# A change to a kernel

A Trainium2 kernel in Tile. Each change is traced through the code before it is run; then its result is given, and at the end why.

## The inputs

From the reference program:

~~~python
D_MODEL = 1024
BATCH = 1
SEQ = 512
DEPTH = 2
DEC_BATCH = 1
DEC_SEQ = 512
PAST_LEN = 128
RET_WIDTH = D_MODEL // 2
RET_HEADS = 4
RET_HEAD_DIM = RET_WIDTH // RET_HEADS
HY_WIDTH = D_MODEL // 4
POOL_WIDTH = D_MODEL // 4
POOL_GROUPS = 4
POOL_GROUP_DIM = POOL_WIDTH // POOL_GROUPS
POOL_WINDOWS = (2, 4, 8, 16)
IN_WIDTH = 4 * RET_WIDTH + 3 * HY_WIDTH + POOL_WIDTH
CHUNK = 128
ROPE_THETA = 10000.0
HY_ORDER = 2
HY_EMB_BANDS = 16
HY_EMB_DIM = 1 + 2 * HY_EMB_BANDS
HY_FILTER_HIDDEN = 64
HY_MIN_DECAY = math.log(1e-2) / 1.5
HY_MAX_DECAY = math.log(1e-2) / 0.3
D_FF = 2816
PLE_DIM = 256
EPS = 1e-6
kernel_name = "hybrid_retention_hyena_pool_encoder"
~~~

The reference program's inputs, by name, type and shape:

~~~text
x_prompt: float32 [1, 512, 1024]
x_sample: float32 [1, 512, 1024]
p_prompt: float32 [2, 1, 512, 256]
p_sample: float32 [2, 1, 512, 256]
norm_mix: float32 [2, 1024]
w_in: float32 [2, 1024, 3072]
ret_decay_fwd: float32 [2, 4]
ret_decay_bwd: float32 [2, 4]
ret_gn: float32 [2, 512]
hy_short_conv: float32 [2, 3, 768]
hy_w1: float32 [2, 33, 64]
hy_b1: float32 [2, 64]
hy_freq: float32 [2, 64]
hy_w2: float32 [2, 64, 64]
hy_b2: float32 [2, 64]
hy_w3: float32 [2, 64, 1024]
hy_bias: float32 [2, 2, 256]
pool_w: float32 [2, 4, 64, 64]
pool_scale: float32 [2, 256]
w_out: float32 [2, 1024, 1024]
norm_ffn: float32 [2, 1024]
ffn_w_up: float32 [2, 1024, 5632]
ffn_conv: float32 [2, 3, 2816]
ffn_w_down: float32 [2, 2816, 1024]
ple_w: float32 [2, 256, 1024]
ple_gate_w: float32 [2, 1024, 1024]
ple_norm: float32 [2, 1024]
norm_final: float32 [1024]
~~~

## The kernel

This version passes the check below. Parts that the changes do not touch are left out, as marked.

~~~python
from contextlib import ExitStack
import numpy as np
import concourse.bass as bass
import concourse.tile as tile
from concourse import mybir
from concourse._compat import with_exitstack
F32 = mybir.dt.float32
F16 = mybir.dt.float16
I32 = mybir.dt.int32
ACTF = mybir.ActivationFunctionType
ALU = mybir.AluOpType
PSUM = bass.MemoryType.PSUM
DRAM = bass.MemoryType.DRAM
T = 512
DM = 1024
NB = DM // 128
DEPTH = 2
# ... lines 18 to 24 stand in the diff
QS = 8.0
PS = 8.0
# ... lines 27 to 73 stand in the diff
        return (eng or self.nc.vector).tensor_tensor(out=out, in0=in0, in1=in1, op=op)
    def ts(self, out, in0, s1, s2=None, op0=ALU.mult, op1=None, eng=None):
# ... lines 76 to 86 stand in the diff
            self.tt(lo, src, hi, ALU.subtract)
        else:
            self.stt(lo, src, scale, hi, ALU.mult, ALU.subtract)
# ... lines 90 to 115 stand in the diff
        for i, kb in enumerate(order):
            first, last = i == 0, i == len(order) - 1
            x = xs[kb]
# ... lines 119 to 122 left out
        self.nc.tensor.matmul(out, lh, rh, start=first, stop=False)
        self.nc.tensor.matmul(out, lh, rl, start=False, stop=False)
        self.nc.tensor.matmul(out, ll, rh, start=False, stop=last)
    def rsqrt(self, src, n, scale):
        st = lambda dt, nm: self.sp.tile([128, 16], dt, tag="st", name=nm)[:, :n]
        nh, y, t, sh = st(F32, "nh"), st(I32, "y"), st(F32, "t"), st(I32, "sh")
        self.ts(t, src, scale, EPS, ALU.mult, ALU.add)
        self.ts(nh, t, -0.5)
        self.ts(sh, t.bitcast(I32), 1, None, ALU.logical_shift_right)
        self.ts(y, sh, -1.0, float(0x5F3759DF), ALU.mult, ALU.add)
        yf = y.bitcast(F32)
        for _ in range(3):
            self.tt(t, yf, yf, ALU.mult)
# ... lines 136 to 184 stand in the diff
            self.ts(f[:, 84:86], v[:, V_PSC:V_PSC + 2], MIXS)
            self.ts(f[:, 86:90], v[:, V_GN:V_GN + 4], MIXS / (PS * VS))
            self.vec.append(v)
            self.hcw.append(f[:, 0:18])
            self.fcw.append(f[:, 18:84])
# ... lines 190 to 197 stand in the diff
        ax, y, s, z, p = st("ax"), st("yy"), st("ss"), st("zz"), st("pp")
        self.ts(ax, x, -1.0)
        self.tt(ax, ax, x, ALU.min)
        self.act(y, ax, ACTF.Exp)
        self.ts(z, y, 2.0, None, ALU.add)
        self.nc.vector.reciprocal(out=z, in_=z)
        self.tt(s, y, z, ALU.mult)
        self.tt(z, s, s, ALU.mult)
        nc_ = [2.0 / (2 * k + 1) for k in range(9)]
        self.ts(p, z, nc_[8], nc_[7], ALU.mult, ALU.add)
        for k in range(6, -1, -1):
            self.tt(p, p, z, ALU.mult)
            self.ts(p, p, nc_[k], None, ALU.add)
# ... lines 211 to 232 stand in the diff
        c1 = 6.28125
        c2 = float(np.float32(2 * np.pi - c1))
# ... lines 235 to 243 left out
    def filter_thread(self, l, ev):
        nc, io = self.nc, self.io
# ... lines 246 to 250 left out
        for o in range(2):
            w = self.g(name="w3")
            self.load(w[0:64, :], io["w3"][l][:, o * T:(o + 1) * T])
            w3.append(w)
# ... lines 255 to 279 stand in the diff
                hf = self.g([128, 2, HYW], name="hfb")
                self.tt(hf, p.rearrange("p (d c) -> p d c", d=2), decb, ALU.mult)
                if j == 0:
                    nc.vector.memset(hf[0:1, 1, :], 0.0)
# ... lines 284 to 301 stand in the diff
            for dst, X, op in ((sa, S, ALU.add), (sb, S, ALU.subtract), (da, D, ALU.add), (db, D, ALU.subtract)):
                t = self.g(name="fold")
# ... lines 304 to 307 left out
        nc.vector.tensor_copy(sa1[0:1, :], sb[0][0:1, :])
        nc.vector.tensor_copy(sb[0][0:1, :], fl(S[0])[0:1, :])
# ... lines 310 to 319 stand in the diff
            kt = self.g(name="khat")
# ... lines 321 to 333 stand in the diff
        self.act(c, p, ACTF.Copy, scale=w[:, n + j:n + j + 1])
        self.stt(c[:, 1:T], p[:, 0:T - 1], w[:, j:j + 1], c[:, 1:T])
        self.stt(c[:, 0:T - 1], p[:, 1:T], w[:, 2 * n + j:2 * n + j + 1], c[:, 0:T - 1])
        return c
    def fold(self, c):
        ab = self.g([128, 2, 256], name="ab")
# ... lines 340 to 346 left out
        for kb in range(2):
# ... lines 348 to 357 left out
    def spectrum(self, u, o, pr):
# ... lines 359 to 361 left out
        for cs in range(2):
            ab = (par + cs) % 2
# ... lines 364 to 367 left out
        kr = self.kr[pr][:, o * HYW:(o + 1) * HYW]
        kd = self.kd[pr][:, o * HYW:(o + 1) * HYW]
        bc = lambda a: a.rearrange("p (o c) -> p o c", o=1).to_broadcast([128, 2, HYW])
        t1 = self.g([128, 2, HYW], name="t1")
        t2 = self.g([128, 2, HYW], name="t2")
# ... lines 373 to 383 left out
    def inverse(self, y, cb):
# ... lines 385 to 396 left out
        self.act(qs, p[:, 1], scale=1.0 / 512)
        out = self.g(name="yv")
# ... lines 399 to 405 stand in the diff
            self.load(f, self.io["dft_f"][i])
            self.fwd.append(f)
        for i in range(4):
            f = self.g([128, 2, 2, 256], F16, name="inv")
            self.load(f, self.io["dft_i"][i])
            self.inv.append(f)
    def pooling(self, p, b, rc):
        nc = self.nc
        gq = nc.gpsimd
# ... lines 415 to 445 left out
    def values(self, l, hf, h, s, tp, out):
# ... lines 447 to 449 left out
        for i in range(2):
            tok = slice((tp * 2 + i) * 128, (tp * 2 + i + 1) * 128)
# ... lines 452 to 455 left out
        mu = self.sp.tile([128, 16], F32, tag="st", name="mu")[:, 0:4]
# ... lines 457 to 463 left out
    def norm_steps(self, acc, scale, out):
        nc = self.nc
        cs = self.bank(name="cs")
# ... lines 467 to 482 stand in the diff
            self.stt(t, x[m], gain[:, m:m + 1], out[0], ALU.mult, ALU.mult)
            hm = self.g([128, 2, T], F16, name="h")
# ... lines 485 to 493 stand in the diff
        self.split(out[:, 0], out[:, 1], q, self.pscale[l][:, b:b + 1])
# ... lines 495 to 513 stand in the diff
                yield evs[4:6]
            ab = []
            for cb in range(2):
                z = self.inverse(y, cb)
                if o == 0:
                    self.tt(z, z, hy[2 + cb], ALU.mult)
                    ab.append(self.fold(z))
                else:
                    mx = self.g([128, 2, T], F16, name="mixh")
# ... lines 523 to 532 stand in the diff
            kk = slice(kb * 128, (kb + 1) * 128)
            k, q = qk["k"], qk["q"]
            self.pass3(p, k[:, 0, kk], k[:, 1, kk], q[:, 0], q[:, 1], True, True)
            t = self.g(name="st")
            self.stt(t, p, PS / (QS * QS * 128.0 ** 0.5), dec[:, (3 - kb) * 128:(3 - kb) * 128 + T], ALU.mult, ALU.mult)
# ... lines 538 to 544 stand in the diff
            j = (kb % 2) * 2 + hd % 2
            self.pass3(p, vt[:, 0, j], vt[:, 1, j], pt[kb][:, 0], pt[kb][:, 1], kb == 0, kb == 3)
        sq = self.g(name="sq")
# ... lines 548 to 583 stand in the diff
                if name[0] == "v":
                    if name[2] == "0":
                        v.append([])
                        for tp in range(2):
                            self.values(l, int(name[1]), h, s, tp, v[-1])
                            yield 5.2, 0.0
# ... lines 590 to 602 stand in the diff
                        pw = self.g(name="poolw")
                        self.load(pw[:, 0:256], io["poolw"][l])
# ... lines 605 to 610 left out
                elif name[0] == "q":
                    qk = {"q": self.rotate(p)}
# ... lines 613 to 616 left out
                else:
# ... lines 618 to 621 left out
                    dec = self.dp.tile([128, 896], F32, tag="dec", name="dec")
                    nc.sync.dma_start(out=dec, in_=self.ddec[l, hd])
                    yield 5.15, 0.0
                    done.append(Event())
# ... lines 626 to 631 stand in the diff
            for m in range(NB):
                t = self.g(name="x")
                self.load(t, src[s, m])
                p = self._proj(l, f"o{m}", mix, s)
# ... lines 636 to 681 stand in the diff
                w = self.weight(l, f"p{m // 4}", s)[:, :, (m % 4) * 256:(m % 4 + 1) * 256]
                p = self.bank(name="pe")
# ... lines 684 to 686 left out
                acc = self.sumsq(acc, t)
                e.append(t)
                yield 1.3, 0.0
            ev = Event()
            self.spawn(self.ple_thread(e, acc, vec, ev))
            acc = None
            for m in range(NB):
# ... lines 694 to 697 left out
                if m == 0:
                    yield [ev]
                self.tt(sg, sg, e[m], ALU.mult, nc.gpsimd)
# ... lines 701 to 717 stand in the diff
            self.stt(e[m], e[m], vec[:, V_PLE + m:V_PLE + m + 1], out[0], ALU.mult, ALU.mult)
        yield 0.0, 1.0
        ev.set()
    def spawn(self, gen):
        t = Thread(gen, len(self.threads))
        t.ready = self.clock
        self.threads.append(t)
        return t
    def schedule(self, mains):
        for t in mains:
            t.main = True
        while True:
            live = [t for t in self.threads if not t.over]
# ... lines 731 to 733 left out
            for t in live:
                if t.wait is not None:
                    if any(e.time is None for e in t.wait):
                        continue
                    t.ready = max([t.ready] + [e.time for e in t.wait])
                    t.wait = None
                if t is mains[0] and not mains[1].over and self.pos[0] - self.pos[1] >= LAG:
                    continue
                able.append(t)
            now = [t for t in able if t.ready <= self.clock + 0.05]
# ... lines 744 to 750 stand in the diff
    def _proj(self, l, nm, h, s, n=8):
        p = self.bank(name=nm)
# ... lines 753 to 771 stand in the diff
        self.owner = None
    def set(self, time=None):
        self.time = Thread.now if time is None else time
class Thread:
# ... lines 776 to 781 stand in the diff
            r = next(self.gen)
        except StopIteration:
            self.over = True
            return
        if isinstance(r, list):
            self.wait = list(r)
        else:
            k.clock += r[0]
            self.ready = k.clock + r[1]
# ... lines 791 to 797 stand in the diff
    lo = (a - hi.astype(np.float64)).astype(np.float16)
    return hi, lo
def tables():
# ... lines 801 to 803 left out
    half = 64
    inv = f4(10000.0) ** (-np.arange(half, dtype=f4) / f4(half))
# ... lines 806 to 827 left out
    dec = np.exp(-(tl * deltas[None, :]).astype(np.float64)).astype(f4)[order]
# ... lines 829 to 834 left out
        for cs in range(2):
# ... lines 836 to 849 left out
    mats = []
    for kind, pr in (("r", 0), ("r", 1), ("n", 0), ("r", 2), ("r", 3), ("i", 0), ("i", 1), ("i", 2), ("i", 3)):
# ... lines 852 to 861 left out
def pack(inp, depth=DEPTH):
# ... lines 863 to 874 left out
    for l in range(depth):
# ... lines 876 to 888 left out
            put(l, f"g{h}", wi[:, 1536 + h * 128:1664 + h * 128])
        for m in range(NB):
# ... lines 891 to 897 stand in the diff
            put(l, f"fu{j}", a["ffn_w_up"][l][:, DFF + j * 128:DFF + (j + 1) * 128])
    out["w"] = w.reshape(depth * NT, 128, 1024)
    col = lambda v: v.reshape(-1, 128).T
    vec = np.zeros((depth, 128, V_END), f4)
# ... lines 902 to 925 left out
def kernel(**inputs):
# ... lines 927 to 929 left out
    arrays, io = {}, {}
    for name, v in pack(inputs).items():
        arrays[f"in_{name}"] = v
        io[name] = nc.dram_tensor(f"in_{name}", v.shape, mybir.dt.from_np(v.dtype), kind="ExternalInput").ap()
# ... lines 934 to 939 left out
~~~

## The check

Each version is built for the chip and then run in the instruction-level simulator with its race detector on. The run must end, and the outputs must be finite and agree with the reference within bounds. A version can fail by a data race, a semaphore race, a deadlock, NaN or inf, wrong values, a read of memory that it has not written, or a refusal by the build. The simulator fills memory that was never written with NaN and refuses most reads of bytes that still belong to an earlier tile. Tile gives a tile its slot at its first write; tiles of one tag take their slots in the order in which the code first writes them, while other ready work may be reordered; a deadlock over slots is found when the kernel is built. The race detector takes semaphore waits and drains, with what follows from them, as order. Queue order serves between TensorE's matmuls and transposes, except in the row-tile case below; on another engine it does not order a compute instruction's write after an earlier compute instruction's read, whatever the distance. It also counts as data races, when nothing orders them, two engines on one PSUM bank and 32-partition quadrant, reads included; two matmuls from different row tiles of one tiling mode into one bank and quadrant; and two Pool instructions in which different Q7 cores both read or both write the same 16 partitions, the cores being counted from each operand's start partition. A wait on an engine's compute instruction covers its earlier compute instructions. Most reads of SBUF or PSUM bytes last written under another tensor's name are refused, padding included.

## Change 1, to the kernel above

~~~diff
--- before.py
+++ after.py
@@ -18,7 +18,7 @@
 HEADS = 4
 DFF = 2816
 NPAIR = DFF // 128
-THIRDS = [(0, 8), (8, 15), (15, 22)]
+PARTS = [(0, 6), (6, 12), (12, 17), (17, 22)]
 HYW = 256
 EPS = 1e-6
 WS = 64.0
@@ -27,47 +27,87 @@
 VS = 4.0
 MIXS = 16.0
 FFS = 8.0
-LAG = 3
-AHEAD = 2
+RS = 64.0
+LAG = 5
+PLAIN = 2
+LAT = {
+    "cs": (0.9, 8.0),
+    "h": (0.0, 8.0),
+    "pool": (0.0, 11.0),
+    "fold": (0.0, 6.0),
+    "tok": (0.9, 4.0),
+    "spec": (0, 10.0),
+    "inv": (0, 8.0),
+    "qk": (0.0, 5.0),
+    "pt": (2.6, 8.0),
+    "ov": (2.6, 3.0),
+    "mixr": (0.0, 3.5),
+    "x": (0, 3.0),
+    "act": (0, 2.5),
+    "xs": (0.0, 1.0),
+    "e": (0.0, 3.0),
+    "xf": (0.0, 4.0),
+}
+AHEAD = 21.0
+WBUFS = 9
 V_NMIX, V_NFFN, V_PLE, V_GN, V_HYC, V_FC, V_PSC, V_LGF, V_LGB, V_END = 0, 8, 16, 24, 28, 46, 112, 114, 118, 122
 def tile_order():
-    names = ["hy0", "hy1", "hy2", "hy3", "pl0", "pl1", "hy4", "hy5", "v00", "v01", "v10", "v11"]
-    for h in range(HEADS):
-        names += [f"q{h}", f"k{h}", f"g{h}"]
+    names = ["v00", "v01", "v10", "v11"]
+    for h, more in enumerate((["hy0", "hy1", "hy2", "hy3"], ["hy4", "hy5", "pl0"], ["pl1"], [])):
+        names += [f"q{h}", f"k{h}", f"g{h}"] + more
     names += [f"o{m}" for m in range(NB)]
-    for t, (a, b) in enumerate(THIRDS):
-        for j in range(a, b):
-            names += [f"fg{j}", f"fu{j}"]
-        names += [f"d{t}_{m}" for m in range(NB)]
-    names += ["p0", "p1"]
-    names += [f"s{m}" for m in range(NB)]
-    return names
-TILES = tile_order()
+    for j in range(PLAIN):
+        names += [f"fg{j}", f"fu{j}"]
+    tiles, steps = list(names), list(names)
+    for j in range(PLAIN, NPAIR):
+        tiles += [f"fg{j}", f"fu{j}"]
+        seven = [f"f{j}.{q}" for q in range(7)]
+        if j == PLAIN:
+            steps += seven
+        else:
+            last = steps.pop(cut)
+            steps[cut:cut] = [seven[0], last, seven[1], seven[2]]
+            steps += seven[3:]
+        cut = len(steps) - 1
+        for t, (a, b) in enumerate(PARTS):
+            if j == b - 1:
+                ds = [f"d{t}_{m}" for m in range(NB)]
+                tiles += ds
+                steps += ds
+    more = ["p0", "p1"] + [f"s{m}" for m in range(NB)]
+    return tiles + more, steps + more
+def step_time(name):
+    if "." in name:
+        return 2.58
+    if name[0] == "d":
+        a, b = PARTS[int(name[1])]
+        return 1.29 * (b - a)
+    return 10.3
+TILES, STEPS = tile_order()
 TILE_AT = {n: i for i, n in enumerate(TILES)}
-NT = len(TILES)
+STEP_AT = {n: i for i, n in enumerate(STEPS)}
+NT, NS = len(TILES), len(STEPS)
 class Trunk:
     def __init__(self, ctx, tc, io, dbg=None, depth=DEPTH):
         self.tc, self.nc, self.io, self.dbg, self.depth = tc, tc.nc, io, dbg or {}, depth
         pool = lambda name, bufs, **k: ctx.enter_context(tc.tile_pool(name=name, bufs=bufs, **k))
         self.cp = pool("const", 1)
-        self.wr = pool("wraw", 3)
-        self.wp = pool("wsplit", LAG + AHEAD + 2)
-        self.gp = pool("gen", 70)
+        self.wr = pool("wraw", 4)
+        self.wp = pool("wsplit", WBUFS)
+        self.gp = pool("gen", 64)
         self.pp = pool("pad", 4)
         self.dp = pool("decay", 2)
         self.sp = pool("stat", 12)
         self.ps = pool("psum", 8, space=PSUM)
         self.dr = pool("dram", 1, space=DRAM)
         self.wt = {}
-        self.wnext = 0
-        self.last_act = None
+        self.plan_weights()
     def g(self, shape=(128, T), dt=F32, name="g"):
         return self.gp.tile(list(shape), dt, tag="g", name=name)
     def bank(self, shape=(128, T), dt=F32, name="ps"):
         return self.ps.tile(list(shape), dt, tag="ps", name=name)
     def act(self, out, in_, func=ACTF.Copy, **k):
-        self.last_act = self.nc.scalar.activation(out=out, in_=in_, func=func, **k)
-        return self.last_act
+        return self.nc.scalar.activation(out=out, in_=in_, func=func, **k)
     def stt(self, out, in0, scalar, in1, op0=ALU.mult, op1=ALU.add):
         return self.nc.vector.scalar_tensor_tensor(out=out, in0=in0, scalar=scalar, in1=in1, op0=op0, op1=op1)
     def tt(self, out, in0, in1, op, eng=None):
@@ -76,11 +116,9 @@
         k = {} if op1 is None else {"op1": op1}
         return (eng or self.nc.vector).tensor_scalar(out=out, in0=in0, scalar1=s1, scalar2=s2, op0=op0, **k)
     def load(self, out, in_):
-        if self.last_act is None:
-            self.nc.sync.dma_start(out=out, in_=in_)
-        else:
-            with self.tc.issue_after(self.last_act.ins if hasattr(self.last_act, "ins") else self.last_act):
-                self.nc.scalar.dma_start(out=out, in_=in_)
+        self.nc.sync.dma_start(out=out, in_=in_)
+    def store(self, out, in_):
+        self.nc.scalar.dma_start(out=out, in_=in_)
     def split(self, hi, lo, src, scale=1.0):
         self.act(hi, src, scale=scale)
         if isinstance(scale, float) and scale == 1.0:
@@ -90,26 +128,88 @@
     def dump(self, name, ap):
         if name in self.dbg:
             self.nc.sync.dma_start(out=self.dbg[name], in_=ap)
-    def prep(self, upto):
-        total = self.depth * NT
-        while self.wnext < min(upto + 1, total):
-            i = self.wnext
-            name = TILES[i % NT]
-            n = 1024
-            if name[0] == "d":
-                a, b = THIRDS[int(name[1])]
-                n = (b - a) * 128
-            raw = self.wr.tile([128, 1024], F32, tag="wraw", name="wraw")
-            spl = self.wp.tile([128, 2, 1024], F16, tag="wspl", name="wspl")
-            self.nc.sync.dma_start(out=raw[:, :n], in_=self.io["w"][i][:, :n])
-            self.split(spl[:, 0, :n], spl[:, 1, :n], raw[:, :n], WS)
-            self.wt[i] = spl
-            self.wnext += 1
-    def weight(self, layer, name, s):
-        i = layer * NT + TILE_AT[name]
-        self.pos[s] = i
-        self.prep(i + AHEAD)
-        return self.wt[i]
+    def plan_weights(self):
+        self.pieces, self.need, self.at = [], [], []
+        clock, wants = 0.0, []
+        for i in range(self.depth * NS):
+            l, name = divmod(i, NS)
+            name = STEPS[name]
+            j, _, q = name.partition(".")
+            if not q:
+                self.pieces.append((self.piece_tile, l, name))
+                wants.append(self.pieces[-1])
+            else:
+                if q == "0":
+                    at = len(self.pieces) - (5 if self.pieces[-1][0] == self.piece_pair else 0)
+                    self.pieces.insert(at, (self.piece_load, l, j))
+                    self.pieces += [(self.piece_pair, l, j, k) for k in range(7)]
+                wants.append((self.piece_pair, l, j, (0, 2, 3, 4, 5, 6, 6)[int(q)]))
+            self.at.append(clock)
+            clock += step_time(name)
+        where = {p[1:]: k for k, p in enumerate(self.pieces)}
+        for w in wants:
+            self.need.append(max(self.need[-1:] + [where[w[1:]] + 1]))
+        self.wnext = 0
+        self.live = []
+    def room(self):
+        here = min(self.pos)
+        self.live = [u for u in self.live if u >= here]
+        return len(self.live) < WBUFS
+    def prep(self, i):
+        while self.wnext < self.need[i]:
+            assert self.room()
+            self.piece()
+        k = i
+        while k + 1 < len(self.at) and self.at[k + 1] <= self.at[i] + AHEAD:
+            k += 1
+        while self.wnext < self.need[k] and self.room():
+            self.piece()
+    def piece(self):
+        p = self.pieces[self.wnext]
+        p[0](*p[1:])
+        self.wnext += 1
+    def wtile(self, l, last):
+        self.live.append(l * NS + STEP_AT[last])
+        return self.wp.tile([128, 2, 1024], F16, tag="wspl", name="wspl")
+    def raw(self, l, name):
+        n = 1024
+        if name[0] == "d":
+            a, b = PARTS[int(name[1])]
+            n = (b - a) * 128
+        raw = self.wr.tile([128, 1024], F32, tag="wraw", name="wraw")
+        self.load(raw[:, :n], self.io["w"][l * NT + TILE_AT[name]][:, :n])
+        return raw, n
+    def piece_tile(self, l, name):
+        raw, n = self.raw(l, name)
+        spl = self.wtile(l, name)
+        self.split(spl[:, 0, :n], spl[:, 1, :n], raw[:, :n], WS)
+        self.wt[l, name] = spl
+    def piece_load(self, l, j):
+        self.wt[l, j] = [self.raw(l, "fg" + j[1:])[0], self.raw(l, "fu" + j[1:])[0]]
+    def piece_pair(self, l, j, k):
+        g, u = self.wt[l, j]
+        a11, a12, a21, a22 = g[:, 0:512], g[:, 512:1024], u[:, 0:512], u[:, 512:1024]
+        if k in (0, 1, 3, 5):
+            self.wt[l, j, k] = self.wtile(l, f"{j}.{(1, 6, 3, 5)[(0, 1, 3, 5).index(k)]}")
+        t, half, q, src = ((0, 0, 0, a11), (1, 0, 6, a22), (0, 1, 1, a22), (3, 0, 2, a12), (3, 1, 3, a11),
+                           (5, 0, 4, a12), (5, 1, 5, a21))[k]
+        gq = self.nc.gpsimd
+        if k == 2:
+            self.tt(a22, a21, a22, ALU.add, gq)
+            self.tt(a21, a11, a21, ALU.subtract, gq)
+        elif k == 4:
+            self.tt(a11, a22, a11, ALU.subtract, gq)
+        elif k == 5:
+            self.tt(a12, a12, a11, ALU.subtract, gq)
+        w = self.wt[l, j, t][:, :, half * 512:half * 512 + 512]
+        self.split(w[:, 0], w[:, 1], src, WS)
+        self.wt[l, f"{j}.{q}"] = w
+    def weight(self, l, name, *ss):
+        i = l * NS + STEP_AT[name]
+        for s in ss:
+            self.pos[s] = i
+        self.prep(i)
+        return self.wt[l, name]
     def mm3(self, out, w, xs, n=8, order=None):
         order = list(order or range(n))
         wv = w[:, :, 0:n * 128].rearrange("p l (k f) -> p l k f", k=n)
@@ -136,49 +236,31 @@
             self.tt(t, t, nh, ALU.mult)
             self.stt(yf, t, 1.5, yf, ALU.add, ALU.mult)
         return yf
-    def rstd_bank(self, acc, scale):
-        nc = self.nc
-        cs = self.bank(name="cs")
-        for b in range(4):
-            nc.tensor.matmul(cs[:, b:b + 1], acc[:, b * 128:(b + 1) * 128], self.ones[:, 0:1], start=True, stop=True)
-        r = self.rsqrt(cs[:, 0:4], 4, scale)
-        dg = self.g(name="dg")
-        for b in range(4):
-            self.ts(dg[:, b * 128:(b + 1) * 128], self.ident, r[:, b:b + 1])
-        out = self.bank(name="rb")
-        nc.tensor.matmul(out, self.ones, dg, start=True, stop=True)
-        return out
-    def sumsq(self, acc, x, scale=1.0):
+    def sumsq(self, acc, x, scale=1.0, eng=None):
         sq = self.g(name="sq")
         self.act(sq, x, ACTF.Square, scale=scale)
         if acc is None:
             return sq
         new = self.g(name="acc")
-        self.tt(new, acc, sq, ALU.add, self.nc.gpsimd)
+        self.tt(new, acc, sq, ALU.add, eng)
         return new
-    def norm_h(self, x, acc, gain):
-        rb = self.rstd_bank(acc, 1.0 / DM)
-        h = []
-        for m in range(NB):
-            t = self.g(name="hn")
-            self.stt(t, x[m], gain[:, m:m + 1], rb, ALU.mult, ALU.mult)
-            hm = self.g([128, 2, T], F16, name="h")
-            self.split(hm[:, 0], hm[:, 1], t)
-            h.append(hm)
-        return h
-    def consts(self):
+    def load_first(self):
         nc, cp, io = self.nc, self.cp, self.io
         self.ident = cp.tile([128, 128], F32, name="ident")
         self.ident16 = cp.tile([128, 128], F16, name="ident16")
         self.ones = cp.tile([128, 128], F32, name="ones")
         nc.vector.memset(self.ones, 1.0)
-        nc.sync.dma_start(out=self.ident, in_=io["ident"])
+        self.ones16 = cp.tile([128, 128], F16, name="ones16")
+        nc.vector.memset(self.ones16, 1.0 / RS)
+        self.load(self.ident, io["ident"])
         nc.vector.tensor_copy(self.ident16, self.ident)
         self.rope = cp.tile([128, 2, T], F32, name="rope")
+    def consts(self):
+        nc, cp, io = self.nc, self.cp, self.io
         self.vec, self.fcw, self.hcw, self.pscale, self.gns = [], [], [], [], []
         for l in range(self.depth):
             v = cp.tile([128, V_END], F32, name=f"vec{l}")
-            nc.sync.dma_start(out=v, in_=io["vec"][l])
+            self.load(v, io["vec"][l])
             f = cp.tile([128, 108], F32, name=f"scaled{l}")
             self.ts(f[:, 0:18], v[:, V_HYC:V_HYC + 18], 1.0 / WS)
             self.ts(f[:, 18:84], v[:, V_FC:V_FC + 66], 1.0 / WS)
@@ -190,8 +272,9 @@
             self.pscale.append(f[:, 84:86])
             self.gns.append(f[:, 86:90])
         self.nfin = cp.tile([128, NB], F32, name="nfin")
-        nc.sync.dma_start(out=self.nfin, in_=io["nfin"])
+        self.load(self.nfin, io["nfin"])
         self.ddec = self.dr.tile([self.depth, HEADS, 128, 896], F32, name="ddec")
+        self.ksp = self.dr.tile([9, 128, T], F32, name="ksp")
         self.xsp = self.dr.tile([2, NB, 128, T], F32, name="xsp")
     def log_sigmoid(self, out, x, n):
         st = lambda nm: self.sp.tile([128, 16], F32, tag="st", name=nm)[:, :n]
@@ -211,22 +294,23 @@
         self.tt(p, p, s, ALU.mult)
         self.ts(ax, x, 0.0, None, ALU.min)
         self.tt(out, ax, p, ALU.subtract)
-    def decay_tables(self):
+    def decay_thread(self, l, ev):
         nc, io = self.nc, self.io
         dpm = [[self.g(name="dpm")[:, 0:448] for _ in range(2)] for _ in range(2)]
         for c in range(2):
             for k in range(2):
-                nc.sync.dma_start(out=dpm[c][k], in_=io["dpm"][:, k, c * 448:(c + 1) * 448])
-        for l in range(self.depth):
-            lg = self.cp.tile([128, 8], F32, name=f"lg{l}")
-            self.log_sigmoid(lg, self.vec[l][:, V_LGF:V_LGF + 8], 8)
-            for h in range(HEADS):
-                for c in range(2):
-                    d = self.g(name="dect")[:, 0:448]
-                    self.ts(d, dpm[c][1], lg[:, 4 + h:5 + h])
-                    self.stt(d, dpm[c][0], lg[:, h:h + 1], d)
-                    self.act(d, d, ACTF.Exp)
-                    nc.sync.dma_start(out=self.ddec[l, h][:, c * 448:(c + 1) * 448], in_=d)
+                self.load(dpm[c][k], io["dpm"][:, k, c * 448:(c + 1) * 448])
+        lg = self.cp.tile([128, 8], F32, name=f"lg{l}")
+        self.log_sigmoid(lg, self.vec[l][:, V_LGF:V_LGF + 8], 8)
+        yield 0.0, 4.0
+        for h in range(HEADS):
+            for c in range(2):
+                d = self.g(name="dect")[:, 0:448]
+                self.ts(d, dpm[c][1], lg[:, 4 + h:5 + h])
+                self.stt(d, dpm[c][0], lg[:, h:h + 1], d)
+                self.act(d, d, ACTF.Exp)
+                self.store(out=self.ddec[l, h][:, c * 448:(c + 1) * 448], in_=d)
+            yield 0.0, 8.0
     def sine(self, a):
         k = self.g(name="sk")[0:64, :]
         big = 12582912.0
@@ -255,25 +339,29 @@
         bias = self.g(name="bias")
         self.load(bias, io["hbias"][l])
         w1, w2, b1, fr, b2 = fw[0:33, 0:64], fw[0:64, 64:128], fw[0:64, 128:129], fw[0:64, 129:130], fw[0:64, 130:131]
+        yield 0.0, 0.0
         a = self.g(name="fa")
         p = self.bank(name="fp")
         nc.tensor.matmul(p[0:64, :], w1, ft[0:33, :], start=True, stop=True)
         self.ts(a[0:64, :], p[0:64, :], b1, fr, ALU.add, ALU.mult)
         self.sine(a[0:64, :])
-        yield 0.9, 5.0
+        yield 0.9, 8.0
         a2 = self.g(name="fa2")
         p = self.bank(name="fp")
         nc.tensor.matmul(p[0:64, :], w2, a[0:64, :], start=True, stop=True)
         self.ts(a2[0:64, :], p[0:64, :], b2, fr, ALU.add, ALU.mult)
         self.sine(a2[0:64, :])
-        yield 0.9, 5.0
+        yield 0.9, 8.0
         S = [self.g([128, 2, HYW], name=f"fs{j}") for j in range(4)]
         D = [self.g([128, 2, HYW], name=f"fd{j}") for j in range(4)]
         tot = self.g([128, 2, HYW], name="ftot")
+        decs = []
+        for j in range(2):
+            dec = self.g(name="fdec")
+            self.load(dec, io["fdecay"][:, 2 * j:2 * j + 2])
+            decs.append(dec)
         for j in range(4):
-            dec = self.g(name="fdec")
-            self.load(dec[:, 0:HYW], io["fdecay"][:, j])
-            decb = dec[:, 0:HYW].rearrange("p (o c) -> p o c", o=1).to_broadcast([128, 2, HYW])
+            decb = decs[j // 2][:, (j % 2) * HYW:(j % 2 + 1) * HYW].rearrange("p (o c) -> p o c", o=1).to_broadcast([128, 2, HYW])
             for o in range(2):
                 p = self.bank(name="fp")
                 nc.tensor.matmul(p, a2[0:64, j * 128:(j + 1) * 128], w3[o][0:64, :], start=True, stop=True)
@@ -284,18 +372,18 @@
                 ab = self.g([128, 2, HYW], name="fabs")
                 self.act(ab, hf, ACTF.Abs)
                 if j == 0:
-                    self.tt(tot[:, o], ab[:, 0], ab[:, 1], ALU.add, nc.gpsimd)
+                    self.tt(tot[:, o], ab[:, 0], ab[:, 1], ALU.add)
                 else:
-                    self.tt(tot[:, o], tot[:, o], ab[:, 0], ALU.add, nc.gpsimd)
-                    self.tt(tot[:, o], tot[:, o], ab[:, 1], ALU.add, nc.gpsimd)
+                    self.tt(tot[:, o], tot[:, o], ab[:, 0], ALU.add)
+                    self.tt(tot[:, o], tot[:, o], ab[:, 1], ALU.add)
                 self.tt(S[j][:, o], hf[:, 0], hf[:, 1], ALU.add)
                 self.tt(D[j][:, o], hf[:, 0], hf[:, 1], ALU.subtract)
-                yield 0.9, (0.0 if (j, o) != (3, 1) else 6.0)
+                yield 0.9, (3.0 if (j, o) != (3, 1) else 9.0)
         p = self.bank(name="fp")
         nc.tensor.matmul(p, self.ones, tot.rearrange("p o c -> p (o c)"), start=True, stop=True)
         rec = self.g(name="frec")
         nc.vector.reciprocal(out=rec, in_=p)
-        yield 0.9, 6.0
+        yield 0.9, 12.0
         fl = lambda t: t.rearrange("p o c -> p (o c)")
         sa, sb, da, db = [], [], [], []
         for k in range(2):
@@ -310,10 +398,15 @@
         nc.vector.tensor_copy(da[0][0:1, :], fl(D[2])[0:1, :])
         use = [("r", 0, sa), ("r", 1, [sa1, sa[1]]), ("n", 0, sa), ("r", 2, sb), ("r", 3, sb),
                ("i", 0, db), ("i", 1, db), ("i", 2, da), ("i", 3, da)]
-        self.kr, self.kd, self.kn = [None] * 4, [None] * 4, None
+        if l == 0:
+            self.kr, self.kd, self.kn = [None] * 4, [None] * 4, None
+        mats = []
         for i, (kind, pr, src) in enumerate(use):
-            m = self.g([128, 2, 128], name="fmat")
-            self.load(m, io["fdft"][i])
+            while len(mats) < min(i + 3, len(use)):
+                m = self.g([128, 2, 128], name="fmat")
+                self.load(m, io["fdft"][len(mats)])
+                mats.append(m)
+            m = mats[i]
             p = self.bank(name="fp")
             for k in range(2):
                 nc.tensor.matmul(p, m[:, k, :], src[k], start=k == 0, stop=k == 1)
@@ -321,13 +414,16 @@
             self.tt(kt, p, rec, ALU.mult)
             if kind != "i":
                 self.tt(kt, kt, bias, ALU.add, nc.gpsimd)
-            if kind == "r":
+            if l > 0:
+                self.store(out=self.ksp[i], in_=kt)
+            elif kind == "r":
                 self.kr[pr] = kt
             elif kind == "n":
                 self.kn = kt
             else:
                 self.kd[pr] = kt
-            yield 1.75, 0.0
+            kt = None
+            yield 1.75, 2.0
         ev.set()
     def conv3(self, p, w, j, n):
         c = self.g(name="conv")
@@ -399,7 +495,13 @@
         self.stt(out[:, 0:256], p[:, 0], 1.0 / 512, qs, ALU.mult, ALU.add)
         self.stt(out[:, 511:255:-1], p[:, 0], 1.0 / 512, qs, ALU.mult, ALU.subtract)
         return out
-    def load_dft(self):
+    def load_dft(self, l):
+        if l > 0:
+            k = []
+            for i in range(9):
+                k.append(self.g(name="khat"))
+                self.load(k[i], self.ksp[i])
+            self.kr, self.kd, self.kn = k[0:2] + k[3:5], k[5:9], k[2]
         self.fwd, self.inv = [], []
         for i in range(4):
             f = self.g([128, 2, 2, 256], F16, name="fwd")
@@ -467,16 +569,23 @@
         for b in range(4):
             nc.tensor.matmul(cs[:, b:b + 1], acc[:, b * 128:(b + 1) * 128], self.ones[:, 0:1], start=True, stop=True)
         r = self.rsqrt(cs[:, 0:4], 4, scale)
-        dg = self.g(name="dg")
+        rh = self.sp.tile([128, 16], F16, tag="st", name="rh")[:, 0:4]
+        rl = self.sp.tile([128, 16], F32, tag="st", name="rl")[:, 0:4]
+        self.ts(rh, r, RS)
+        self.stt(rl, r, RS, rh, ALU.mult, ALU.subtract)
+        dg = self.g([128, 2, T], F16, name="dg")
         for b in range(4):
-            self.ts(dg[:, b * 128:(b + 1) * 128], self.ident, r[:, b:b + 1])
-        yield 0.2, 3.0
+            self.ts(dg[:, 0, b * 128:(b + 1) * 128], self.ident16, r[:, b:b + 1], RS, ALU.mult, ALU.mult)
+            self.ts(dg[:, 1, b * 128:(b + 1) * 128], self.ident16, rl[:, b:b + 1])
+        yield LAT["cs"]
         rb = self.bank(name="rb")
-        nc.tensor.matmul(rb, self.ones, dg, start=True, stop=True)
+        nc.tensor.matmul(rb, self.ones16, dg[:, 0], start=True, stop=False)
+        nc.tensor.matmul(rb, self.ones16, dg[:, 1], start=False, stop=True)
         out.append(rb)
-        yield 0.86, 0.0
-    def h_steps(self, x, acc, gain, h):
+        yield 0.44, 0.0
+    def h_steps(self, s, x, acc, gain, h, keep=None):
         out = []
+        self.threads[s].urgent = True
         yield from self.norm_steps(acc, 1.0 / DM, out)
         for m in range(NB):
             t = self.g(name="hn")
@@ -485,9 +594,12 @@
             self.act(hm[:, 0], t)
             self.tt(hm[:, 1], t, hm[:, 0], ALU.subtract, self.nc.gpsimd if m % 2 else None)
             h.append(hm)
-        yield 0.0, 7.0
+            if keep is not None:
+                keep.append(t)
+        yield LAT["h"]
+        self.threads[s].urgent = False
     def pool_thread(self, l, b, m, u, pw, mix, ev):
-        yield 0.0, 11.0
+        yield LAT["pool"]
         q = self.bank(name="pq")
         self.nc.tensor.matmul(q, pw, m, start=True, stop=True)
         out = self.g([128, 2, T], F16, name="mixp")
@@ -495,19 +607,19 @@
         mix[6 + b] = out
         yield 0.86, 2.0
         ev.set()
-    def hyena_thread(self, hy, evs, mix, ev):
+    def hyena_thread(self, l, hy, evs, mix, ev):
         yield evs[0:2]
         ab = [self.fold(hy[cb]) for cb in range(2)]
-        yield 0.0, 4.0
+        yield LAT["fold"]
         for o in range(2):
             u = self.to_tokens(ab)
-            yield 0.9, 3.0
+            yield LAT["tok"]
             if o == 0:
-                yield [self.khat_ev]
+                yield [self.khat_ev[l]]
             y = []
             for pr in range(4):
                 y.append(self.spectrum(u, o, pr))
-                yield 1.3, (0.0 if pr < 3 else 7.0)
+                yield 1.3, (0.0 if pr < 3 else LAT["spec"][1])
             if o == 0:
                 yield evs[2:4]
             else:
@@ -523,10 +635,10 @@
                     self.stt(z, z, MIXS, hy[4 + cb], ALU.mult, ALU.mult)
                     self.split(mx[:, 0], mx[:, 1], z)
                     mix[4 + cb] = mx
-                yield 2.6, (0.0 if cb == 0 else 5.0)
+                yield 2.6, (0.0 if cb == 0 else LAT["inv"][1])
         ev.set()
     def head_thread(self, l, hd, qk, v, sg, dec, mix, ev):
-        yield 0.0, 3.0
+        yield LAT["qk"]
         pt = []
         for kb in range(4):
             p = self.bank(name="sc")
@@ -538,7 +650,7 @@
             s = self.g([128, 2, T], F16, name="pt")
             self.split(s[:, 0], s[:, 1], t)
             pt.append(s)
-        yield 2.6, 4.0
+        yield LAT["pt"]
         p = self.bank(name="ov")
         for kb in range(4):
             vt = v[hd // 2][kb // 2]
@@ -548,36 +660,37 @@
         self.act(sq, p, ACTF.Square, scale=1.0 / (PS * VS))
         t = self.g(name="rr")
         self.stt(t, p, self.gns[l][:, hd:hd + 1], sg, ALU.mult, ALU.mult)
-        yield 2.6, 1.5
+        yield LAT["ov"]
         out = []
         yield from self.norm_steps(sq, 1.0 / 128, out)
         self.tt(t, t, out[0], ALU.mult)
         mx = self.g([128, 2, T], F16, name="mixr")
         self.split(mx[:, 0], mx[:, 1], t)
         mix[hd] = mx
-        yield 0.0, 2.5
+        yield LAT["mixr"]
         ev.set()
     def main_thread(self, s):
         nc, io = self.nc, self.io
+        me = self.threads[s]
         x = []
         acc = None
         for m in range(NB):
             t = self.g(name="x")
             nc.sync.dma_start(out=t, in_=io["x"][s, m])
             x.append(t)
+        yield 0.0, 0.0
+        self.threads[s].urgent = True
         for m in range(NB):
             acc = self.sumsq(acc, x[m])
-        yield 0.0, 10.0
+        yield 0.0, (9.0 if s == 0 else 4.0)
         for l in range(self.depth):
             vec = self.vec[l]
             h = []
-            yield from self.h_steps(x, acc, vec[:, V_NMIX:V_NMIX + NB], h)
+            yield from self.h_steps(s, x, acc, vec[:, V_NMIX:V_NMIX + NB], h)
             x = None
             hw = self.hcw[l]
             mix = [None] * NB
             done = []
-            if s == 0:
-                self.load_dft()
             hy, hev = [], [Event() for _ in range(6)]
             v = []
             for name in TILES[:TILE_AT["o0"]]:
@@ -590,13 +703,15 @@
                     continue
                 p = self._proj(l, name, h, s)
                 if name[:2] == "hy":
+                    if name == "hy0" and s == 0:
+                        self.load_dft(l)
                     j = int(name[2])
                     hy.append(self.conv3(p, hw, j, 6))
                     yield 5.15, 0.0
-                    hev[j].set(self.clock + 2.5)
+                    hev[j].set(self.clock + 3.0)
                     if j == 0:
                         done.append(Event())
-                        self.spawn(self.hyena_thread(hy, hev, mix, done[-1]))
+                        self.spawn(self.hyena_thread(l, hy, hev, mix, done[-1]))
                 elif name[:2] == "pl":
                     b = int(name[2])
                     if b == 0:
@@ -626,6 +741,8 @@
                     self.spawn(self.head_thread(l, hd, qk, v, sg, dec, mix, done[-1]))
             h = None
             yield done
+            if s == 0 and l + 1 < self.depth:
+                self.spawn(self.filter_thread(l + 1, self.khat_ev[l + 1]))
             src = io["x"] if l == 0 else self.xsp
             x = []
             acc = None
@@ -636,46 +753,48 @@
                 self.stt(t, p, 1.0 / (WS * MIXS), t)
                 acc = self.sumsq(acc, t)
                 x.append(t)
-                yield 5.15, (0.0 if m < 7 else 3.0)
+                me.urgent = m == 7
+                yield 5.15, (0.0 if m < 7 else LAT["x"][1])
             mix = None
             h = []
-            yield from self.h_steps(x, acc, vec[:, V_NFFN:V_NFFN + NB], h)
-            fcw = self.fcw[l]
-            for ti, (a, b) in enumerate(THIRDS):
-                acts = []
-                for j in range(a, b):
-                    c = self.conv3(self._proj(l, f"fg{j}", h, s), fcw, j, NPAIR)
-                    self.act(c, c, ACTF.Gelu_apprx_tanh)
-                    yield 5.15, 0.0
-                    p = self._proj(l, f"fu{j}", h, s)
-                    self.stt(c, p, FFS / WS, c, ALU.mult, ALU.mult)
-                    at = self.g([128, 2, T], F16, name="at")
-                    self.split(at[:, 0], at[:, 1], c)
-                    acts.append(at)
-                    yield 5.15, (0.0 if j < b - 1 else 2.5)
-                if ti == 2:
-                    h = None
-                for m in range(NB):
-                    p = self._proj(l, f"d{ti}_{m}", acts, s, n=b - a)
-                    self.stt(x[m], p, 1.0 / (WS * FFS), x[m])
-                    yield 0.645 * (b - a), 0.0
-                if ti == 1 and s == 1 and l + 1 < self.depth:
-                    self.khat_ev = Event()
-                    self.spawn(self.filter_thread(l + 1, self.khat_ev))
+            f = self.ffn[l]
+            yield from self.h_steps(s, x, acc, vec[:, V_NFFN:V_NFFN + NB], h, f.hn[s])
+            f.h[s], f.x[s] = h, x
+            if s == 1:
+                self.ffn_sums(f)
+            for j in range(PLAIN):
+                c = self.conv3(self._proj(l, f"fg{j}", h, s), self.fcw[l], j, NPAIR)
+                self.act(c, c, ACTF.Gelu_apprx_tanh)
+                yield 5.15, 0.0
+                self.gated(f, s, c, self._proj(l, f"fu{j}", h, s))
+                c = None
+                yield 5.15, 0.0
+            h = None
+            if s == 0:
+                yield [f.done]
+            else:
+                yield from self.ffn_joint(l, f)
+                f.done.set(self.clock)
+                yield 0.0, 0.0
+            acts, t = f.acts[s], len(PARTS) - 1
+            f.acts[s] = None
+            pe = []
+            for k in range(2):
+                pin = self.g(name="pin")
+                self.load(pin, io["p"][l, s, k])
+                q = self.g([128, 2, T], F16, name="psp")
+                self.split(q[:, 0], q[:, 1], pin)
+                pe.append(q)
+            for m in range(NB):
+                self.down(l, t, m, s, acts, x)
+                yield 0.645 * len(acts), 0.0
             acts = None
             xs = []
             for m in range(NB):
                 t = self.g([128, 2, T], F16, name="xs")
                 self.split(t[:, 0], t[:, 1], x[m])
                 xs.append(t)
-            pe = []
-            for k in range(2):
-                t = self.g(name="pin")
-                self.load(t, io["p"][l, s, k])
-                q = self.g([128, 2, T], F16, name="psp")
-                self.split(q[:, 0], q[:, 1], t)
-                pe.append(q)
-            yield 0.0, 3.0
+            yield LAT["xs"]
             e = []
             acc = None
             for m in range(NB):
@@ -701,17 +820,110 @@
                 self.tt(x[m], x[m], sg, ALU.add)
                 acc = self.sumsq(acc, x[m])
                 if l + 1 < self.depth:
-                    nc.sync.dma_start(out=self.xsp[s, m], in_=x[m])
+                    self.store(out=self.xsp[s, m], in_=x[m])
             e = xs = None
-            yield 0.0, 4.0
+            me.urgent = True
+            yield LAT["xf"]
         out = []
         yield from self.norm_steps(acc, 1.0 / DM, out)
         for m in range(NB):
             t = self.g(name="out")
             self.stt(t, x[m], self.nfin[:, m:m + 1], out[0], ALU.mult, ALU.mult)
             nc.sync.dma_start(out=io["y"][s, m], in_=t)
+    def gated(self, f, s, c, up):
+        self.stt(c, up, FFS / WS, c, ALU.mult, ALU.mult)
+        at = self.g([128, 2, T], F16, name="at")
+        self.split(at[:, 0], at[:, 1], c)
+        f.acts[s].append(at)
+    def ffn_sums(self, f):
+        (a, b), gq = f.hn, self.nc.gpsimd
+        f.sums = [[], [], [], []]
+        def part(i, t):
+            o = self.g([128, 2, T], F16, name="hs")
+            self.split(o[:, 0], o[:, 1], t)
+            f.sums[i].append(o)
+        for k in range(4):
+            self.tt(a[k], b[k], a[k], ALU.subtract, gq if k % 2 else None)
+            part(0, a[k])
+        for k in range(4):
+            self.tt(b[k], b[k + 4], b[k], ALU.subtract, gq)
+            self.tt(b[k + 4], b[k + 4], a[k], ALU.subtract)
+            part(1, b[k + 4])
+        for k in range(4):
+            part(2, b[k])
+        for k in range(4):
+            self.tt(a[k + 4], a[k + 4], b[k + 4], ALU.subtract, gq)
+            part(3, a[k + 4])
+        f.hn = None
+    def down(self, l, t, m, s, acts, x):
+        p = self._proj(l, f"d{t}_{m}", acts, s, n=len(acts))
+        self.stt(x[m], p, 1.0 / (WS * FFS), x[m])
+    def ffn_joint(self, l, f):
+        nc, fcw = self.nc, self.fcw[l]
+        b11, b21, b22 = f.h[0][0:4], f.h[0][4:8], f.h[1][4:8]
+        t1, t2, t3, t4 = f.sums
+        f.h = f.sums = None
+        right = (b11, t1, b21, t2, b22, t3, t4)
+        state = {}
+        first = STEP_AT[f"f{PLAIN}.0"]
+        end = STEP_AT[f"d{len(PARTS) - 1}_0"]
+        for name in STEPS[first:end]:
+            if name[0] == "d":
+                t, m = int(name[1]), int(name[3:])
+                for s in range(2):
+                    if m == 0:
+                        f.down[s], f.acts[s] = f.acts[s], f.acts[s][PARTS[t][1] - PARTS[t][0]:]
+                    self.weight(l, name, 0, 1)
+                    self.down(l, t, m, s, f.down[s][:PARTS[t][1] - PARTS[t][0]], f.x[s])
+                    if m == NB - 1:
+                        f.down[s] = None
+                yield 1.29 * (PARTS[t][1] - PARTS[t][0]), 0.0
+                continue
+            j, q = name[1:].split(".")
+            j, q = int(j), int(q)
+            w = self.weight(l, name, 0, 1)
+            st = state.setdefault(j, {})
+            if q in (0, 1, 2):
+                st["XYZ"[q]] = self.bank(name="f" + "xyz"[q])
+            p = st["XYZXYXX"[q]]
+            self.product(p, w, right[q], q < 3)
+            if q == 0:
+                st["r1"] = self.g(name="r1")
+                self.act(st["r1"], p)
+            elif q == 1:
+                st["r5"] = self.g(name="r5")
+                self.act(st["r5"], p)
+            elif q == 2:
+                self.tt(st["r1"], p, st["r1"], ALU.add)
+                st["c0"] = self.conv3(st.pop("r1"), fcw, j, NPAIR)
+                self.act(st["c0"], st["c0"], ACTF.Gelu_apprx_tanh)
+                del st["Z"]
+            elif q == 3:
+                st["r2"] = self.g(name="r2")
+                self.act(st["r2"], p)
+            elif q == 4:
+                self.tt(st["r2"], p, st["r2"], ALU.add)
+                st["c1"] = self.conv3(st.pop("r2"), fcw, j, NPAIR)
+                self.act(st["c1"], st["c1"], ACTF.Gelu_apprx_tanh)
+                del st["Y"]
+            elif q == 5:
+                self.tt(st["r5"], p, st["r5"], ALU.add)
+                self.gated(f, 1, st.pop("c1"), st.pop("r5"))
+            else:
+                self.gated(f, 0, st.pop("c0"), p)
+                del state[j]
+            st = p = None
+            yield 2.58, 0.0
+    def product(self, out, w, xs, first):
+        for kb in range(4):
+            wh, wl = (w[:, i, kb * 128:(kb + 1) * 128] for i in range(2))
+            mm = lambda a, b, start=False, stop=False: self.nc.tensor.matmul(
+                out, a, b, start=start, stop=stop, skip_group_check=not first)
+            mm(wh, xs[kb][:, 0], start=first and kb == 0)
+            mm(wh, xs[kb][:, 1])
+            mm(wl, xs[kb][:, 0], stop=kb == 3)
     def ple_thread(self, e, acc, vec, ev):
-        yield 0.0, 3.0
+        yield LAT["e"]
         out = []
         yield from self.norm_steps(acc, 1.0 / DM, out)
         for m in range(NB):
@@ -744,7 +956,7 @@
             if not now:
                 first = min(t.ready for t in able)
                 now = [t for t in able if t.ready <= first + 0.05]
-            now.sort(key=lambda t: (t.main, t.at))
+            now.sort(key=lambda t: (t.main and not t.urgent, t.at))
             t = now[0]
             self.clock = max(self.clock, t.ready)
             t.step(self)
@@ -753,19 +965,33 @@
         self.mm3(p, self.weight(l, nm, s), h, n=n)
         return p
     def run(self):
-        self.consts()
         self.threads = []
         self.clock = 0.0
         self.pos = [0, 0]
+        self.khat_ev = [Event() for _ in range(self.depth)]
+        self.ffn = [Ffn() for _ in range(self.depth)]
         a = self.spawn(self.main_thread(0))
         b = self.spawn(self.main_thread(1))
+        self.load_first()
         a.step(self)
+        a.step(self)
+        self.consts()
+        f = self.spawn(self.filter_thread(0, self.khat_ev[0]))
+        f.step(self)
+        f.ready = 18.0
+        self.prep(0)
+        b.step(self)
+        b.ready = 24.0
+        b.urgent = True
+        self.load(self.rope, self.io["rope"])
         self.clock = 0.0
-        self.khat_ev = Event()
-        self.spawn(self.filter_thread(0, self.khat_ev))
-        self.nc.sync.dma_start(out=self.rope, in_=self.io["rope"])
-        self.decay_tables()
+        for l in range(self.depth):
+            self.spawn(self.decay_thread(l, None)).ready = 45.0 + 400.0 * l
         self.schedule([a, b])
+class Ffn:
+    def __init__(self):
+        self.h, self.x, self.hn, self.sums = [None, None], [None, None], [[], []], None
+        self.acts, self.down, self.done = [[], []], [None, None], Event()
 class Event:
     def __init__(self):
         self.time = None
@@ -776,6 +1002,7 @@
     now = 0.0
     def __init__(self, gen, at):
         self.gen, self.at, self.ready, self.wait, self.over, self.main = gen, at, 0.0, None, False, False
+        self.urgent = False
     def step(self, k):
         Thread.now = max(self.ready, k.clock)
         try:
@@ -791,7 +1018,7 @@
 @with_exitstack
 def trunk_kernel(ctx: ExitStack, tc: tile.TileContext, io, dbg=None, depth=DEPTH):
     k = Trunk(ctx, tc, io, dbg, depth)
-    with tc.manual_schedule(engines={mybir.EngineType.PE}):
+    with tc.manual_schedule(engines={mybir.EngineType.PE, mybir.EngineType.SP}):
         k.run()
 def _parts(a):
     hi = a.astype(np.float16)
@@ -891,7 +1118,7 @@
             c = slice(m * 128, (m + 1) * 128)
             put(l, f"o{m}", a["w_out"][l][:, c])
             put(l, f"s{m}", a["ple_gate_w"][l][:, c])
-            for t, (k0, k1) in enumerate(THIRDS):
+            for t, (k0, k1) in enumerate(PARTS):
                 put(l, f"d{t}_{m}", a["ffn_w_down"][l][k0 * 128:k1 * 128, c])
         for j in range(NPAIR):
             put(l, f"fg{j}", a["ffn_w_up"][l][:, j * 128:(j + 1) * 128])
~~~

### Trace

1. Hunks in order.
- Constants: `THIRDS` becomes `PARTS` (6, 6, 5, 5), with `LAT`, `WBUFS = 9`, `RS`, `LAG = 5`.
- `tile_order` returns `TILES` and `STEPS`. The new steps are `f{j}.{q}`, seven per pair j ≥ 2.
- Pools: wraw 3→4, wsplit 7→9, gen 70→64.
- `load` goes on sync, and `store` is new on scalar.
- `plan_weights`, `room` and `piece_*` are new, and `prep` and `weight` are rewritten.
- The sums of squares leave Pool, `ones16` is new, and `decay_thread` is now a thread.
- The filter uses paired `fdec` loads, prefetched `fmat`, and a `ksp` DRAM spill for l > 0.
- `norm_steps` uses an fp16 hi/lo diagonal. `h_steps` keeps `hn`.
- `main_thread` has two plain pairs, then `ffn_joint`, then the last part.
- `ffn_sums`, `product`, `gated` and `down` are new. The start order in `run` changes, and SP joins the manual schedule.

2. Step list, run by hand. For j=2 the seven steps are appended and `cut` indexes f2.6. For j=3, f2.6 is popped and `[f3.0, f2.6, f3.1, f3.2]` goes in, then f3.3 to f3.6. At j=5, `cut` is taken before the d0 names are appended, so j=6 puts f6.0, f5.6, f6.1, f6.2 before d0_0. Does d0 see six products per stream? Plain gives 2, and j=2..5 gives 4 by f5.6, so yes. At the end, f21.6 directly precedes d3_0. 22−17=5 acts remain for `self.down(l, t, m, s, acts, x)`, which matches `PARTS[3]`.

3. Weight side of the joint product. The raw tiles hold a11, a12 (gate) and a21, a22 (up).
- k=0 splits a11 to q0, and k=1 splits a22 to q6 before it is changed.
- k=2 makes a22=a21+a22 (S1) and a21=a11−a21 (S3), and gives S1 to q1.
- k=3 gives a12 to q2.
- k=4 makes a11=S1−a11 (S2) for q3.
- k=5 makes a12=a12−S2 (S4) for q4.
- k=6 gives S3 to q5.

Is any source overwritten early? a11 is needed by k=2 and changed at k=4; a21 is read before it is written. None is. The Pool operands all start at partition 0, so each core keeps its own partitions.

4. Activation side. a[k]=b12−b11=T1; b[k]=b22−b12=T3; b[k+4]=b22−T1=T2; a[k+4]=b21−T2. In the second loop b[k] reads b[k+4] before that is replaced. `right` is (b11,T1,b21,T2,b22,T3,b21−T2).
- X: a11·b11, then +S2·T2, then +S3·T3, then +a22(b21−T2).
- Y: S1·T1, then +S4·b22.
- Z: a12·b21.

C11 = r1+Z. C12 = (X after q3)+Y. C22 = (X after q5)+r5. C21 = X after q6. With S2=a21+a22−a11 these are the Winograd identities. c0 joins C21 for stream 0, and c1 joins C22 for stream 1. The sign of the last term is right.

5. PSUM bits. q0, q1 and q2 start with `start=first and kb == 0`, each in a bank of its own. q3 to q6 use start False on banks whose bits are set. The Trainium skill's PSUM page says such a matmul adds where the bit is set, that `last_mm` has no effect, and that a synchronised read midway is allowed. No other tile shares X while `st` holds it. `skip_group_check=not first` covers the reopened groups. Banks at f6.2: X5 has been freed, X6, Y6 and Z6 are held, and down needs one or two more. Eight suffice.

6. Weight tile lifetimes. `(1, 6, 3, 5)` gives last steps .1, .6, .3, .5 for the tiles of k=0,1,3,5. The halves hold q0/q1, q6, q2/q3 and q4/q5, so these agree. During d0, f6 keeps three tiles and one d tile is needed: 4 of 9. In the plain region stream 0 is at most 5 steps ahead, so 6 tiles are live and `assert self.room()` holds.

7. Raw slots, four. L3 is inserted five pieces back, after pieces 2.0 and 2.1, so g2,u2,g3,u3 fill four. L4 goes before 3.2 and after 2.6, so the readers of g2,u2 are all earlier in the program. After d tiles `at` is the list's end. The SP order therefore never has a raw load waiting for a reader placed behind it.

8. Norm broadcast. `ones16` is 1/64 and dg holds 64·r. With EPS=1e-6, r ≤ 1000, so the largest value is 64000, under fp16's 65504. The fp16 rounding of ident·r·64 equals `rh`, and `rl` restores the remainder. The two matmuls form one group. Both operands are fp16, and the pointer scalar may be fp32.

9. DRAM spill. Could `load_dft(1)` be traced before the `ksp` stores? The layer 1 filter is spawned before the layer 0 output tiles. It needs roughly 110 units, while the FFN alone needs over 300. Tile then orders the load behind the stores. `ddec`: thread 0 is ready at 45 and writes head 0 at 49. Stream 0 is ready at about 26.3 and needs 20.8 for v and 10.3 for q0 and k0, so it loads `dec` at 57 or later. Non-main threads sort first, which closes it.

10. Stream order. Can stream 1 reach `ffn_sums` with `f.hn[0]` empty? Stream 0 wins ties by `t.at` and leads until it waits on `f.done`. The waits on `done` have similar lengths, so overtaking by the whole lead is unlikely. `f.done` is set after the joint loop, so the wait ends.

11. SBUF bytes. Before: 70·2048+3·4096+7·4096=184320. After: 64·2048+4·4096+9·4096=184320. Only `ones16`, 256 bytes, is added. The pad tiles are left out, so the total cannot be formed.

12. Gen slots. In the joint loop: x 16, b11/b21/b22 12, sums 16, acts 12, and about 3 to 5 temporaries, which is 59 to 61 of 64. In `ffn_sums`: x 16, h 16, kept hn 16, two or so acts, then 4 new at a time with 4 or 8 freed, about 58. The mixer phase, with hyena, heads and khat at once, cannot be summed, because the allocations of `spectrum`, `values` and others are left out. A slot cycle there remains possible.

13. Operand shapes. `self.load(dec, io["fdecay"][:, 2 * j:2 * j + 2])` has a [128,512] destination and a [128,2,256] source. Counts and order agree. Whether the builder wants equal ranks is not stated in the Trainium skill. The later view `(j % 2) * HYW` picks the right half.

14. Weighing. No certain fault is found. The open risks are a slot cycle in the mixer phase with 64 gen slots and the rank mismatch in the `fdec` load. The riskiest new access is the reopened accumulation in X, closed by `start=first and kb == 0` on a bank held in `st`. The forecast is that the version passes.

Verdict before the run: it passes the check (chance of passing: 72 in 100).

### Result

The version passed the check.

## Why change 1 passed

A near version deadlocked:

~~~text
DeadlockException: Deadlock detected!
Tile conv_8000 (needed by I-8001, InstActivation from kernel.py::107) is waiting for a slot of tag 'g' of pool 'gen' (bufs=64); all of that tag's slots are held by at_7507, at_7549, at_7682, at_7734, at_7852, at_7904, bias_7456, conv_7952, fd0_7646, fd1_7647, fd2_7648, fd3_7649, fdec_7653, fs0_7642, fs1_7643, fs2_7644, fs3_7645, ftot_7650, h_4699, h_4704, h_4709, h_4714, h_4719, h_4724, h_4729, h_4734, h_4958, h_4963, h_4968, h_4973, hs_4977, hs_4981, hs_4985, hs_4989, hs_4994, hs_4999, hs_5004, hs_5009, hs_5012, hs_5015, hs_5018, hs_5021, hs_5025, hs_5029, hs_5033, hs_5037, r2_7983, r5_7933,  [cut]
[cut]
~~~

From that version to this one (the hunks that bear on the fault; 5 others are left out):

~~~diff
--- before.py
+++ after.py
@@ -30,4 +30,5 @@
 RS = 64.0
 LAG = 5
+PLAIN = 2
 LAT = {
     "cs": (0.9, 8.0),
@@ -55,10 +56,12 @@
     for h, more in enumerate((["hy0", "hy1", "hy2", "hy3"], ["hy4", "hy5", "pl0"], ["pl1"], [])):
         names += [f"q{h}", f"k{h}", f"g{h}"] + more
-    names += [f"o{m}" for m in range(NB)] + ["fg0", "fu0"]
+    names += [f"o{m}" for m in range(NB)]
+    for j in range(PLAIN):
+        names += [f"fg{j}", f"fu{j}"]
     tiles, steps = list(names), list(names)
-    for j in range(1, NPAIR):
+    for j in range(PLAIN, NPAIR):
         tiles += [f"fg{j}", f"fu{j}"]
         seven = [f"f{j}.{q}" for q in range(7)]
-        if j == 1:
+        if j == PLAIN:
             steps += seven
         else:
@@ -272,4 +275,5 @@
         self.load(self.nfin, io["nfin"])
         self.ddec = self.dr.tile([self.depth, HEADS, 128, 896], F32, name="ddec")
+        self.ksp = self.dr.tile([9, 128, T], F32, name="ksp")
         self.xsp = self.dr.tile([2, NB, 128, T], F32, name="xsp")
     def log_sigmoid(self, out, x, n):
@@ -395,5 +399,6 @@
         use = [("r", 0, sa), ("r", 1, [sa1, sa[1]]), ("n", 0, sa), ("r", 2, sb), ("r", 3, sb),
                ("i", 0, db), ("i", 1, db), ("i", 2, da), ("i", 3, da)]
-        self.kr, self.kd, self.kn = [None] * 4, [None] * 4, None
+        if l == 0:
+            self.kr, self.kd, self.kn = [None] * 4, [None] * 4, None
         mats = []
         for i, (kind, pr, src) in enumerate(use):
@@ -410,5 +415,7 @@
             if kind != "i":
                 self.tt(kt, kt, bias, ALU.add, nc.gpsimd)
-            if kind == "r":
+            if l > 0:
+                self.store(out=self.ksp[i], in_=kt)
+            elif kind == "r":
                 self.kr[pr] = kt
             elif kind == "n":
@@ -416,4 +423,5 @@
             else:
                 self.kd[pr] = kt
+            kt = None
             yield 1.75, 2.0
         ev.set()
@@ -488,5 +496,11 @@
         self.stt(out[:, 511:255:-1], p[:, 0], 1.0 / 512, qs, ALU.mult, ALU.subtract)
         return out
-    def load_dft(self):
+    def load_dft(self, l):
+        if l > 0:
+            k = []
+            for i in range(9):
+                k.append(self.g(name="khat"))
+                self.load(k[i], self.ksp[i])
+            self.kr, self.kd, self.kn = k[0:2] + k[3:5], k[5:9], k[2]
         self.fwd, self.inv = [], []
         for i in range(4):
@@ -602,5 +616,5 @@
             yield LAT["tok"]
             if o == 0:
-                yield [self.khat_ev]
+                yield [self.khat_ev[l]]
             y = []
             for pr in range(4):
@@ -728,4 +742,6 @@
             h = None
             yield done
+            if s == 0 and l + 1 < self.depth:
+                self.spawn(self.filter_thread(l + 1, self.khat_ev[l + 1]))
             src = io["x"] if l == 0 else self.xsp
             x = []
@@ -747,9 +763,11 @@
             if s == 1:
                 self.ffn_sums(f)
-            c = self.conv3(self._proj(l, "fg0", h, s), self.fcw[l], 0, NPAIR)
-            self.act(c, c, ACTF.Gelu_apprx_tanh)
-            yield 5.15, 0.0
-            self.gated(f, s, c, self._proj(l, "fu0", h, s))
-            yield 5.15, 0.0
+            for j in range(PLAIN):
+                c = self.conv3(self._proj(l, f"fg{j}", h, s), self.fcw[l], j, NPAIR)
+                self.act(c, c, ACTF.Gelu_apprx_tanh)
+                yield 5.15, 0.0
+                self.gated(f, s, c, self._proj(l, f"fu{j}", h, s))
+                c = None
+                yield 5.15, 0.0
             h = None
             if s == 0:
@@ -861,7 +879,4 @@
                         f.down[s] = None
                 yield 1.29 * (PARTS[t][1] - PARTS[t][0]), 0.0
-                if (t, m) == (1, NB - 1) and l + 1 < self.depth:
-                    self.khat_ev = Event()
-                    self.spawn(self.filter_thread(l + 1, self.khat_ev))
                 continue
             j, q = name[1:].split(".")
@@ -954,5 +969,5 @@
         self.clock = 0.0
         self.pos = [0, 0]
-        self.khat_ev = Event()
+        self.khat_ev = [Event() for _ in range(self.depth)]
         self.ffn = [Ffn() for _ in range(self.depth)]
         a = self.spawn(self.main_thread(0))
~~~

The place most exposed is the `gen` tag, `bufs=64`, where the layer 1 filter meets the joint FFN. The near version ran `self.spawn(self.filter_thread(l + 1, self.khat_ev))` after part 1's down tiles, inside `ffn_joint`.

Its message prints 48 holders before the cut: 6 `at`, 12 `h`, 16 `hs`, `conv_7952`, `r2_7983`, `r5_7933`, and 11 filter tiles (`bias`, `fdec`, `ftot`, 4 `fs`, 4 `fd`). The 16 cut off are likely the two streams' `x`. All 64 slots were then held when `conv_8000` needed one.

This version spawns the filter after `yield done`, before the output tiles and before the sums and products exist. By the printed yields the filter takes about 102 units, and the 24 output and plain products of both streams take 123.6. It has therefore likely ended near the start of the joint loop.

`self.store(out=self.ksp[i], in_=kt)` keeps its nine results out of `gen` until `load_dft(1)`. The list of `Event`s keeps layer 0's wait separate. The deciding rule, that a first write needs a free slot of its tag, comes from the message and the Tile rules. No run isolates the effect of `PLAIN = 2` or of the spill.

On a chip. No chip run of this version is shown, and a pass in the simulator leaves that open.

The trace in hindsight. Step 12 decided it, but only partly. Its joint tally of 59 to 61 is right only without the filter, whose 11 printed tiles it never counts. Step 9 gives the timing (about 110 against a recount near 102, and 361 for the joint products alone, with the down tiles of parts 0 to 2 adding about 175), yet uses it for store and load order, not for slots.

One reason in step 9 is false as stated: "Non-main threads sort first" does not hold for a main thread with `urgent` set, since the key is `(t.main and not t.urgent, t.at)` and the main threads have the lowest `at`. Its conclusion stands, because stream 0 is no longer urgent when it loads `dec`. Step 10 closes on "unlikely", a guess. Steps 11 and 12 rest on left-out lines. The pass settles the slot doubt of step 12, the `fdec` shapes of step 13 and the stream order of step 10 for this build.

To carry over. When a background thread's spawn point moves in a kernel whose threads share one tag, add its live tiles to the main loop's peak and check from the yields whether the two overlap.
